# A change to a kernel

A Trainium2 kernel in raw Bass. Each change is traced through the code before it is run; then its result is given, and at the end why.

## The inputs

From the reference program:

~~~python
D_MODEL = 1024
BATCH = 1
SEQ = 512
DEPTH = 2
CHUNK = 64
Q_BLOCK = 128
D_MIX = D_MODEL
MLA_HEADS = 8
QK_NOPE = 64
QK_ROPE = 32
V_DIM = 64
Q_LORA = 256
KV_LORA = 128
ROPE_THETA = 10000.0
SGU_GROUPS = 4
SGU_GROUP_DIM = 64
SGU_WIDTH = SGU_GROUPS * SGU_GROUP_DIM
SGU_BLOCK = 128
LRU_HEADS = 4
LRU_HEAD_DIM = 64
LRU_WIDTH = LRU_HEADS * LRU_HEAD_DIM
CONV_W = 4
LRU_C = 8.0
D_IN = Q_LORA + KV_LORA + QK_ROPE + 2 * SGU_WIDTH + 2 * LRU_WIDTH
IN_SPLITS = (Q_LORA,
             Q_LORA + KV_LORA,
             Q_LORA + KV_LORA + QK_ROPE,
             Q_LORA + KV_LORA + QK_ROPE + SGU_WIDTH,
             Q_LORA + KV_LORA + QK_ROPE + 2 * SGU_WIDTH,
             Q_LORA + KV_LORA + QK_ROPE + 2 * SGU_WIDTH + LRU_WIDTH)
D_FF = 2816
N_EXPERTS = 8
TOP_K = 2
D_FF_EXPERT = 1408
N_DENSE = (DEPTH + 1) // 2
N_MOE = DEPTH // 2
NEG_INF = -1e30
kernel_name = "hybrid_mla_sgu_rglru_moe_trunk"
~~~

The reference program's inputs, by name, type and shape:

~~~text
x: float32 [1, 512, 1024]
c: float32 [1, 1024]
w_mod: float32 [2, 1024, 6144]
b_mod: float32 [2, 6144]
pre_mix_g: float32 [2, 1024]
post_mix_g: float32 [2, 1024]
w_in: float32 [2, 1024, 1440]
q_norm_g: float32 [2, 256]
w_uq: float32 [2, 256, 768]
kv_norm_g: float32 [2, 128]
w_ukv: float32 [2, 128, 1024]
sgu_ln_g: float32 [2, 256]
sgu_ln_b: float32 [2, 256]
sgu_w: float32 [2, 4, 128, 128]
sgu_b: float32 [2, 4, 128]
conv_w: float32 [2, 4, 256]
conv_b: float32 [2, 256]
lru_wa: float32 [2, 4, 64, 64]
lru_ba: float32 [2, 256]
lru_wx: float32 [2, 4, 64, 64]
lru_bx: float32 [2, 256]
lru_lambda: float32 [2, 256]
w_o: float32 [2, 1024, 1024]
pre_ffn_g: float32 [2, 1024]
post_ffn_g: float32 [2, 1024]
ffn_w_gate: float32 [1, 1024, 2816]
ffn_w_up: float32 [1, 1024, 2816]
ffn_w_down: float32 [1, 2816, 1024]
moe_router: float32 [1, 1024, 8]
moe_w_gate: float32 [1, 8, 1024, 1408]
moe_w_up: float32 [1, 8, 1024, 1408]
moe_w_down: float32 [1, 8, 1408, 1024]
~~~

## The kernel

This version passes the check below. Parts that the changes do not touch are left out, as marked.

~~~python
from contextlib import ExitStack
import numpy as np
import concourse.bass as bass
from concourse import mybir
F32 = mybir.dt.float32
F32R = mybir.dt.float32r
I32 = mybir.dt.int32
U32 = mybir.dt.uint32
ALU = mybir.AluOpType
ACT = mybir.ActivationFunctionType
AX = mybir.AxisListType
P = 128
L = 2
S = 512
T = S // P
D = 1024
KD = D // P
HEADS, NOPE, ROPE, VD = 8, 64, 32, 64
QL, KVL = 256, 128
HALF = ROPE // 2
QKR = QL + KVL + ROPE
SGU, LRU = 256, 256
NEG = -1e30
SCALE = (NOPE + ROPE) ** -0.5
FF, FFE, E = 2816, 1408, 8
NB = FFE // P
UNIT = 2048
RAWS, SPLS, MRAWS = 4, 3, 6
MAXT = 16
MAXI, MAX2, MAXF = 15, 7, 11
HP = P // 2
ROWS2 = P + HP
NEVER = 1e9
MORE_THAN = ((0, P + HP, 3 * P, NEVER), (P, 2 * P + HP))
MORE_THAN_0 = ((-1, P, 2 * P, 3 * P), (NEVER, NEVER))
SCRATCH_TILES = 19
POOL_MODS = (5, 9)
MOD_AFTER = {0: 5, 2: 6, 4: 7, 6: 8}
MODC = 6 * D // 512
GROUPS = [list(range(0, 6)), list(range(6, 12)), list(range(12, 18)), list(range(18, 22))]
EW = [(0, 512), (512, 512), (1024, 384)]
SCORE_AT = ((5, 384), (6, 0), (5, 0), (4, 0))
SCORE_ORDER = (1, 0, 2, 3)
TURN_BANK = (3, 7)
EU = 4 * len(EW) + (NB + 1) // 2
def plan():
    units = []
    def mod(m):
        for kh in range(2):
            units.append(("mod", m // MODC, m % MODC, kh))
# ... lines 51 to 53 left out
        for part in range(3):
# ... lines 55 to 78 left out
UNITS = plan()
WEIGHTS = [r for r, u in enumerate(UNITS) if u[0] != "mod"]
MODS = [r for r, u in enumerate(UNITS) if u[0] == "mod"]
SB = len(WEIGHTS)
W_IN = [WEIGHTS.index(UNITS.index(("win", l, 0, 0))) for l in range(L)]
W_O = [WEIGHTS.index(UNITS.index(("wo", l, 0, 1))) for l in range(L)]
W_FF = WEIGHTS.index(UNITS.index(("gate", 0, 0, 0)))
def build(nc, a, out):
    with ExitStack() as ctx:
        place = [16512]
        def at(name, offset, shape, dt=F32):
            return nc.alloc_sbuf_tensor_at(name, shape, dt, offset=offset)
        def region(size):
            o = place[0]
            place[0] += size
            return o
        X_, RAW_, HT_, SPL_ = region(16384), region(32768), region(32768), region(49152)
        W_ = region(57856)
        x = at("x", X_, [P, T, D])
        raw = at("raw", RAW_, [P, RAWS, UNIT])
        spl = at("spl", SPL_, [P, SPLS, 2, UNIT], F32R)
# ... lines 100 to 126 left out
        mraw = at("mraw", RAW_, [P, MRAWS, UNIT])
        hTf = at("hTf", HT_, [P, KD, S])
        xgT = at("xgT0", HT_ + 16384, [P, 2, KD, P], F32R)
        xhT = at("xhT", HT_ + 16384 + 8192, [P, KD, 2, HP], F32R)
# ... lines 131 to 137 left out
        aT = at("aT0", W_ + 31232, [P, 2, NB, P], F32R)
        ahT = at("ahT", W_ + 42496, [P, NB, 2, HP], F32R)
# ... lines 140 to 142 left out
        def little(name, shape, dt=F32):
            n = int(np.prod(shape[1:])) * 4
            o = small[0]
            small[0] += (n + 31) // 32 * 32
            return at(name, o, shape, dt)
# ... lines 148 to 176 left out
        def keep(name, shape, dt=F32):
            return at(name, region((int(np.prod(shape[1:])) * 4 + 31) // 32 * 32), shape, dt)
        gp = keep("gp", [P, 3, D])
        ACC_ = place[0]
# ... lines 181 to 215 left out
        ps = ctx.enter_context(nc.psum_tensor("ps", [P, 8, 512], F32))
        tiles_dram = nc.dram_tensor("scratch", ((SCRATCH_TILES + 3) * P, D), F32).ap()
        scratch = tiles_dram[0:SCRATCH_TILES * P, :]
        def sem(name):
            return ctx.enter_context(nc.semaphore(name))
# ... lines 221 to 223 left out
        mod_read, hi_ready, lo_ready, w_used, mod_ps, mod_out = map(sem, (
            "mod_read", "hi_ready", "lo_ready", "w_used", "mod_ps", "mod_out"))
# ... lines 226 to 251 left out
        thr_ready, half_ready = sem("thr_ready"), sem("half_ready")
        pick_ready, first_ps, first_full, first_hi = map(sem, ("pick_ready", "first_ps", "first_full", "first_hi"))
        share_ready, ym_ready, scaled, x_final = map(sem, ("share_ready", "ym_ready", "scaled", "x_final"))
        def of_tiles(name):
            return [sem(name + "_a"), sem(name + "_b")]
        xg_dma, xg_ps, xg_full, xg_hi, xg_ready = map(of_tiles, ("xg_dma", "xg_ps", "xg_full", "xg_hi", "xg_ready"))
        e_silu, e_mul, aT_ps, aT_hi, aT_ready, ye_ev, ye_dma = map(of_tiles, (
            "e_silu", "e_mul", "aT_ps", "aT_hi", "aT_ready", "ye_ev", "ye_dma"))
        yg_dma = [sem(f"yg_dma{t}") for t in range(T)]
        gate_low, gate_sum, up_low, up_sum, ye_low = map(sem, ("gate_low", "gate_sum", "up_low", "up_sum", "ye_low"))
# ... lines 262 to 277 left out
        def score(i):
            bank, c0 = SCORE_AT[i]
            return ps[:, bank, c0:c0 + P * (i + 1)]
        def xn_of(s):
            return xnf if s == 2 else xn
        def height(b):
            return HP if b else P
        def unit_size(j):
            return 4 * EW[j // 4][1] if j < 4 * len(EW) else min(2, NB - 2 * (j - 4 * len(EW))) * D
        def mod_done(m, kh):
            before = sum(c < m for c in POOL_MODS)
            return (pool_read, 2 * before + kh + 1) if m in POOL_MODS else (mod_read, 2 * (m - before) + kh + 1)
        def size_of(u):
            _, k, w = src_of(u)
            return k * w
        def counts(eng):
            n = eng.value_load(eti[0:1, 0:1], min_val=3, max_val=MAXI)
            n2 = eng.value_load(eti[0:1, 1:2], min_val=1, max_val=MAX2)
            return n, n2, eng.value_load(eti[0:1, 2:3], min_val=2, max_val=2 * MAX2)
        block = ctx.enter_context(nc.Block())
        @block.sync
        def _(eng):
# ... lines 300 to 329 left out
                    seen.append((lo_ready, weights))
                if r == 1:
                    eng.dma_start(x[:], a["x"][0].rearrange("(t p) d -> p t d", p=P)).then_inc(x_dma, 16)
                if r == RAWS - 1:
                    parameters()
            def unit(i, e, j):
                if i is None:
                    eng.wait_ge(lo_ready, SB - RAWS + j + 1)
                else:
                    eng.wait_ge(lo_ready, i * EU + (SB + j - MRAWS + 1))
                dst = mraw[:, j % MRAWS, :]
                if j < 4 * len(EW):
                    c0, w = EW[j // 4]
                    name = "moe_w_gate" if j % 4 < 2 else "moe_w_up"
                    kh = j % 2
                    src = a[name][0][bass.ds(e, 1) if i is not None else slice(0, 1), 512 * kh:512 * kh + 512, c0:c0 + w].rearrange(
                        "a (k p) n -> p (a k) n", p=P)
                    dst = dst[:, 0:4 * w].rearrange("p (k n) -> p k n", k=4)
                else:
                    f = 2 * (j - 4 * len(EW))
                    k = min(2, NB - f)
                    src = a["moe_w_down"][0].rearrange("e f n -> (e f) n")[bass.ds(e * FFE + P * f, P * k), :].rearrange(
                        "(k p) n -> p k n", p=P)
                    dst = dst[:, 0:k * D].rearrange("p (k n) -> p k n", k=k)
                eng.dma_start(dst, src).then_inc(mraw_full[j % MRAWS], 16)
            def expert(at):
                return eng.value_load(eti[0:1, bass.ds(at, 1)], min_val=0, max_val=E - 1)
# ... lines 357 to 384 left out
        def _(eng):
# ... lines 386 to 444 left out
            def sgu_mask(l):
                eng.wait_ge(sw_cp, l + 1)
                g.affine_select(out=sguw[:], in_=sguw[:], compare_op=ALU.is_ge, fill=0.0, base=0,
                                pattern=[[0, 4], [1, P]], channel_multiplier=-1).then_inc(sw_ready, 1)
# ... lines 449 to 479 left out
            def item(i, pair, row, next_row, next_pair, pairs_done):
# ... lines 481 to 484 left out
                        xg_dma[b], 16)
                for b in range(2 if pair else 1):
                    eng.wait_ge(scat_dma, 16 * 2 * T)
                    eng.wait_ge(*((ye_ev[0], i + 1) if b == 0 else (ye_ev[1], pairs_done)))
                    g.dma_start(tiles_dram[bass.ds(row + P * b, height(b)), :], ye[b][0:height(b), :]).then_inc(
                        ye_dma[b], 16)
                eng.wait_ge(xg_ready[0], i + 2)
                if next_pair:
                    eng.wait_ge(xg_ready[1], pairs_done + 1)
                eng.wait_ge(lo_ready, i * EU + (SB + EU + 2))
                eng.wait_ge(ye_dma[0], i * 16 + 16)
                if pair:
                    eng.wait_ge(ye_dma[1], pairs_done * 16)
                eng.sem_inc(ye_free, 1)
            with eng.Fori(0, n2) as i:
                item(i * 2, False, n2 * ROWS2 + i * P, i * ROWS2, True, i)
                item(i * 2 + 1, True, i * ROWS2, n2 * ROWS2 + i * P + P, False, i + 1)
            with eng.Fori(n4, n) as k:
                item(k, False, k * P + n2 * HP, k * P + n2 * HP + P, False, None)
# ... lines 504 to 509 left out
        def _(eng):
            mm = nc.tensor.matmul
            def mm3(o, lhs, rhs, start, stop):
                (lh, ll), (rh, rl) = lhs, rhs
                mm(o, lh, rh, start=start, stop=False)
                mm(o, lh, rl, start=False, stop=False)
                return mm(o, ll, rh, start=False, stop=stop)
            def unit_of(s, k, w):
                v = spl[:, s % SPLS, :, 0:k * w].rearrange("p h (k n) -> p h k n", k=k)
                return lambda kk, c0, n: (v[:, 0, kk, c0:c0 + n], v[:, 1, kk, c0:c0 + n])
            def hi_lo(t, k, c0, n):
                return t[:, 0, k, c0:c0 + n], t[:, 1, k, c0:c0 + n]
            def tr(o, i):
                return nc.tensor.transpose(o, i, ident[:])
# ... lines 524 to 539 left out
            def prenorm(s):
                if s:
                    eng.wait_ge(x_upd, T * s)
                for t in range(T):
                    eng.wait_ge(xn_ready, T * s + t + 1)
                    for k in range(KD):
                        last = tr(ps[:, k, P * t:P * t + P], xn_of(s)[:, t, P * k:P * k + P])
                        if t == T - 1:
                            last.then_inc(xT_ps, 1)
            def in_proj(l, part, kh):
                w, bank0, done = ((512, 0, zc_ps), (512, 4, zb_ps), (QKR, 0, za_ps))[part]
                s = W_IN[l] + 2 * part + kh
                u = unit_of(s, 4, w)
                eng.wait_ge(lo_ready, s + 1)
                if part == 0 and kh == 0:
                    for t0 in (0, 2):
                        for kk in range(4):
                            eng.wait_ge(hT_ready, KD * 2 * l + max(kk + 1, t0 + 2))
                            for t in (t0, t0 + 1):
                                last = mm3(ps[:, t, :], u(kk, P * t, P), hi_lo(hT, kk, 0, S), kk == 0, False)
                    last.then_inc(w_used, 1)
                    return
                if part == 2 and kh == 0:
# ... lines 563 to 630 left out
            def queries(l, h):
                n = HEADS * l + h
                if n:
                    eng.wait_ge(q_ev, n)
                if l == 0 and h - 3 in MOD_AFTER:
                    eng.wait_ge(mod_out, MOD_AFTER[h - 3] + 1)
                for k in range(2):
                    last = mm(ps[:, 0, :], wuq[:, k, h, :], qT[:, k, :], start=(k == 0), stop=(k == 1))
                last.then_inc(q_ps, 1)
            def keys(l, h):
                n = HEADS * l + h
                if n:
                    eng.wait_ge(k_ev, n)
                if h == 0:
                    eng.wait_ge(yT_ready, 8 * l + 1)
                mm(ps[0:NOPE, 1, :], wukv[:, h, 0:NOPE], qT[:, 2, :], start=True, stop=True).then_inc(k_ps, 1)
            def scores(l, h):
                n = HEADS * l + h
                eng.wait_ge(q_ev, n + 1)
                eng.wait_ge(k_ev, n + 1)
                if h == 0:
                    eng.wait_ge(v_ready, l + 1)
                    eng.wait_ge(v2_ready, l + 1)
                else:
                    eng.wait_ge(exp_ready, T * n)
                for i in SCORE_ORDER:
                    mm(score(i), qb[:, h % 2, P * i:P * (i + 1)], kb[:, h % 2, 0:P * (i + 1)], start=True,
                       stop=True).then_inc(s_ps, 1)
            def turn(l, h, i):
                n = HEADS * l + h
                eng.wait_ge(pn_ready, T * n + i + 1)
                if T * n + i >= 2:
                    eng.wait_ge(pt_ev, T * n + i - 1)
                for j in range(i + 1):
                    last = tr(ps[:, TURN_BANK[i % 2], P * j:P * j + P], pr[:, i, P * j:P * j + P])
                last.then_inc(pt_ps, 1)
            def values(l, h):
                n = HEADS * l + h
                eng.wait_ge(pt_ev, T * (n + 1))
                if h % 2 == 0:
                    eng.wait_ge(yT_ready, 8 * l + 4 + h // 2)
                o = 64 * (h % 2)
                for j in range(T):
                    last = mm(ps[o:o + 64, 2, P * j:S], vb[:, j, VD * h:VD * h + VD], pT[:, j, P * j:S],
                              start=(j == 0), stop=True, skip_group_check=True)
                last.then_inc(o_ps, 1)
# ... lines 677 to 705 left out
            def out_tile(l, n, i, t):
                u = unit_of(W_O[l] + 2 * n + i, 4, 512)
                for kk in range(4):
                    last = mm3(ps[:, 2 * t + n, :], hi_lo(yT, 4 * (1 - i) + kk, P * t, P), u(kk, 0, 512),
                               i == 0 and kk == 0, i == 1 and kk == 3)
                return last
# ... lines 712 to 728 left out
            def dense():
                s, m, downs = W_FF, 10, 0
                for g, blocks in enumerate(GROUPS):
# ... lines 732 to 763 left out
                    for n in range(2):
                        for f0 in range(blocks[0], blocks[-1] + 1, step):
                            u = unit_of(s, step, 512)
                            eng.wait_ge(lo_ready, s + 1)
                            for t in range(T):
# ... lines 769 to 776 left out
                                if t < 3 and f0 + step > blocks[-1]:
                                    last.then_inc(dn_ps, 1)
                            last.then_inc(w_used, 1)
                            s += 1
                            if f0 == blocks[0]:
# ... lines 782 to 788 left out
                for t in range(T):
                    for n in range(2):
                        u = unit_of(s + n, step, 512)
                        if t == 0:
                            eng.wait_ge(lo_ready, s + n + 1)
                        for i in range(step):
                            if t == 0 and n == 0:
# ... lines 796 to 798 left out
                        if t == 3:
                            last.then_inc(w_used, 1)
                        elif n == 1:
                            last.then_inc(dn_ps, 1)
# ... lines 803 to 821 left out
            def turn_rows(b):
                for k in range(KD):
                    if b:
                        last = nc.tensor.transpose(ps[:, 2, HP * k:HP * k + HP], xg[1][0:HP, P * k:P * k + P],
                                                   ident[0:HP, 0:HP])
                    else:
                        last = tr(ps[:, k // 4, P * (k % 4):P * (k % 4) + P], xg[0][:, P * k:P * k + P])
                last.then_inc(xg_ps[b], 1)
            def mm2(o, both, weight, start, stop):
                wh, wl = weight
                mm(o, both, wh, start=start, stop=False)
                return mm(o, both, wl, start=False, stop=stop)
            def item(i, h, next_pair):
                tiles = 1 if h is None else 2
                count = (i, h)
                def product(b, o, whole, half, k, weight, start, stop):
                    if b:
                        return mm2(o, half[:, k].rearrange("p h q -> p (h q)"), weight, start, stop)
                    return mm3(o, hi_lo(whole, k, 0, P), weight, start, stop)
                def unit(j, k, w):
                    eng.wait_ge(lo_ready, i * EU + (SB + j + 1))
                    return unit_of(SB + j, k, w)
                def turn_act(c):
                    bank = (4, 5, 0)[c]
                    for b in range(tiles):
                        eng.wait_ge(e_mul[b], count[b] * 3 + (c + 1))
                    for b in range(tiles):
                        for q in range(EW[c][1] // P):
                            if b:
                                last = nc.tensor.transpose(ps[:, bank + 2, HP * q:HP * q + HP],
                                                           acte[1][0:HP, P * q:P * q + P], ident[0:HP, 0:HP])
                            else:
                                last = tr(ps[:, bank, P * q:P * q + P], acte[0][:, P * q:P * q + P])
                        last.then_inc(aT_ps[b], 1)
                for c, (c0, w) in enumerate(EW):
                    for part in range(2):
                        for kh in range(2):
                            u = unit(4 * c + 2 * part + kh, 4, w)
                            for b in range(tiles):
                                if c + part + kh == 0:
                                    eng.wait_ge(xg_ready[b], count[b] + 1)
                                if c and kh == 0:
                                    eng.wait_ge(e_mul[b] if part else (e_silu[0], gate_sum)[b], count[b] * 3 + c)
                                for kk in range(4):
                                    k = 4 * kh + kk
                                    last = product(b, ps[:, 2 * b + part, 0:w], xgT, xhT, k, u(kk, 0, w),
                                                   k == 0, k == KD - 1)
                            last.then_inc(w_used, 1)
                        if c and part == 0:
                            if c == 1:
                                eng.wait_ge(ye_free, i + 1)
                            turn_act(c - 1)
                for j in range(4 * len(EW), EU):
                    f0 = 2 * (j - 4 * len(EW))
                    step = min(2, NB - f0)
                    u = unit(j, step, D)
                    for b in range(tiles):
                        eng.wait_ge(aT_ready[b], count[b] * 3 + (3 if f0 >= 8 else 2))
                        for q in range(step):
                            for h in range(2):
                                last = product(b, ps[:, 4 + 2 * b + h, :], aT, ahT, f0 + q, u(q, 512 * h, 512),
                                               f0 + q == 0, f0 + q == NB - 1)
                    last.then_inc(w_used, 1)
                    if f0 == 0:
                        turn_act(2)
                    if f0 == 2:
                        for b in range(tiles):
                            eng.wait_ge(aT_ready[b], count[b] * 3 + 3)
                        eng.wait_ge(xg_dma[0], i * 16 + 16)
                        if next_pair is not None:
                            eng.wait_ge(xg_dma[1], next_pair * 16 + 16)
                        for b in range(1 if next_pair is None else 2):
# ... lines 894 to 940 left out
        def _(eng):
            A = nc.scalar.activation
            chain = [0]
            def link(ins):
                chain[0] += 1
                ins.then_inc(act_chain, 1)
                eng.wait_ge(act_chain, chain[0])
            def hi(s):
                r = WEIGHTS[s]
                n = size_of(UNITS[r])
                eng.wait_ge(raw_full[r % RAWS], 16 * (r // RAWS + 1))
                if s >= SPLS:
                    eng.wait_ge(w_used, s - SPLS + 1)
                A(spl[:, s % SPLS, 0, 0:n], raw[:, r % RAWS, 0:n], ACT.Copy).then_inc(hi_ready, 1)
            def root(out_, in_, scale, e):
                return A(out_, in_, ACT.Sqrt, scale=scale, bias=eps[:, e:e + 1])
            def post_stat(s, t, y, junk):
                link(A(junk, y, ACT.Square, accum_out=ss[:, t:t + 1]))
                root(rms[:, t:t + 1], ss[:, t:t + 1], 1.0 / D, 0).then_inc(pss, 1)
            def pre_stat(s, t):
                if s:
                    eng.wait_ge(x_upd, T * (s - 1) + t + 1)
                elif t == 0:
                    eng.wait_ge(x_dma, 16)
                link(A(xn_of(s)[:, t, :], x[:, t, :], ACT.Square, accum_out=ss[:, t:t + 1]))
                root(rms[:, t:t + 1], ss[:, t:t + 1], 1.0 / D, 0).then_inc(rms_ready, 1)
            def update(s, tile):
                for t in range(T):
                    tile(t)
                    if t:
                        pre_stat(s + 1, t - 1)
                pre_stat(s + 1, T - 1)
# ... lines 973 to 986 left out
            def tile_hi(k, bank):
                A(yT[:, 0, k, :], ps[:, bank, :], ACT.Copy).then_inc(yT_hi, 1)
            def mixer(l):
# ... lines 990 to 1034 left out
                def keys(h):
                    n = HEADS * l + h
                    eng.wait_ge(k_ps, n + 1)
                    if h >= 2:
                        eng.wait_ge(s_ps, T * (n - 1))
                    A(kb[0:NOPE, h % 2, :], ps[0:NOPE, 1, :], ACT.Copy).then_inc(k_ev, 1)
                def weights(h, i):
                    n = HEADS * l + h
                    eng.wait_ge(nm_ready, n + 1)
                    if h:
                        eng.wait_ge(pt_ps, T * (n - 1) + i + 1)
                    A(pr[:, i, 0:P * (i + 1)], score(i), ACT.Exp, scale=SCALE, bias=am[:, 1, h % 4, i:i + 1],
                      accum_out=st8[:, 2, 4 * (h % 2) + i:4 * (h % 2) + i + 1]).then_inc(exp_ready, 1)
                def turned(h, i):
                    n = HEADS * l + h
                    if h:
                        eng.wait_ge(o_ps, n)
                    eng.wait_ge(pt_ps, T * n + i + 1)
                    w = P * (i + 1)
                    A(pT[:, 0:i + 1, P * i:w], ps[:, TURN_BANK[i % 2], 0:w].rearrange("p (j q) -> p j q", j=i + 1),
                      ACT.Copy).then_inc(pt_ev, 1)
# ... lines 1056 to 1081 left out
                else:
                    for j in range(2):
                        eng.wait_ge(mraw_full[j], 16)
                        eng.wait_ge(w_used, SB + j - SPLS + 1)
                        for q in range(2):
                            c = slice(D * q, D * q + D)
                            A(spl[:, (SB + j) % SPLS, 0, c], mraw[:, j, c], ACT.Copy).then_inc(half_ready, 1)
                def tile(t):
                    eng.wait_ge(*((wo_ps, 6 * l + 4 + t) if t < 3 else (w_used, W_O[l] + 4)))
                    post_stat(2 * l, t, ps[:, 2 * t:2 * t + 2, :], xn[:, t, :].rearrange("p (n c) -> p n c", n=2))
                update(2 * l, tile)
            def dense():
                s, f = W_FF, 0
                def evict(w_end):
                    eng.wait_ge(*w_end)
                    if f >= 2:
                        eng.wait_ge(act_mul, f - 1)
                    A(sgf[:, f % 2, :], ps[:, 2 * (f % 2), :], ACT.Silu).then_inc(silu_ready, 1)
                    eng.wait_ge(act_mul, f + 1)
                    A(act[:, 0, f % 6, :], actf[:, f % 2, :], ACT.Copy).then_inc(act_hi, 1)
                for g, blocks in enumerate(GROUPS):
                    for c in range(blocks[0] // 2, blocks[-1] // 2 + 1):
                        hi(s + 2)
                        evict((gu_ps, c + 1))
                        f += 1
                        hi(s + 3)
                        evict((w_used, s + 2))
                        f += 1
                        s += 2
                    for i in range(4 if g < 3 else 1):
                        hi(s + 2)
                        s += 1
                def tile(t):
                    eng.wait_ge(dn_ev, 24 + t + 1)
                    post_stat(1, t, yf[:, t, :], xnf[:, t, :])
                update(1, tile)
                hi(s + 2)
            def experts():
                eng.wait_ge(gexp_in, 1)
                A(ge[:, 0, :], ge[:, 0, :], ACT.Exp).then_inc(gexp, 1)
                def part(i, j):
                    eng.wait_ge(mraw_full[j % MRAWS], i * (16 * EU // MRAWS) + 16 * (j // MRAWS + 1))
                    eng.wait_ge(w_used, i * EU + (SB + j - SPLS + 1))
                    w = unit_size(j % EU)
                    for q in range(2):
                        c = slice(w // 2 * q, w // 2 * q + w // 2)
                        A(spl[:, (SB + j) % SPLS, 0, c], mraw[:, j % MRAWS, c], ACT.Copy).then_inc(half_ready, 1)
                def rows(b, count):
                    eng.wait_ge(xg_ps[b], count)
                    o = xhfull if b else xfull
                    for k in range(KD):
                        src = ps[:, 2, HP * k:HP * k + HP] if b else ps[:, k // 4, P * (k % 4):P * (k % 4) + P]
                        ins = A(o[:, k, :], src, ACT.Identity, scale=modn[:, 3, k:k + 1], bias=modn[:, 2, k:k + 1])
                    ins.then_inc(xg_full[b], 1)
                    eng.wait_ge(xg_full[b], count)
                    A(xhT[:, :, 0, :] if b else xgT[:, 0], o[:], ACT.Copy).then_inc(xg_hi[b], 1)
                def item(i, h, next_pair):
                    tiles = 1 if h is None else 2
                    count = (i, h)
                    def silu(c):
                        eng.wait_ge(w_used, i * EU + (SB + 4 * c + 2))
                        w = EW[c][1]
                        if c:
                            eng.wait_ge(e_mul[0], i * 3 + c)
                        A(sge[0][:, 0:w], ps[:, 0, 0:w], ACT.Silu).then_inc(e_silu[0], 1)
                        if tiles == 2:
                            if c:
                                eng.wait_ge(e_mul[1], h * 3 + c)
                            A(sge[1][0:HP, 0:w], ps[HP:P, 2, 0:w], ACT.Copy).then_inc(gate_low, 1)
                    def silu_half(c):
                        eng.wait_ge(gate_sum, h * 3 + (c + 1))
                        w = EW[c][1]
                        A(sge[1][0:HP, 0:w], sge[1][0:HP, 0:w], ACT.Silu).then_inc(e_silu[1], 1)
                    def up_half(c):
                        eng.wait_ge(w_used, i * EU + (SB + 4 * c + 4))
                        w = EW[c][1]
                        A(acte[1][0:HP, 0:w], ps[HP:P, 3, 0:w], ACT.Copy).then_inc(up_low, 1)
                    def turned(c):
                        w = EW[c][1]
                        for b in range(tiles):
                            eng.wait_ge(aT_ps[b], count[b] * 3 + (c + 1))
                            if b:
                                A(ahT[:, 4 * c:4 * c + w // P, 0, :],
                                  ps[:, (6, 7, 2)[c], 0:w // 2].rearrange("p (f q) -> p f q", q=HP),
                                  ACT.Copy).then_inc(aT_hi[1], 1)
                            else:
                                A(aT[:, 0, 4 * c:4 * c + w // P, :].rearrange("p f q -> p (f q)"),
                                  ps[:, (4, 5, 0)[c], 0:w], ACT.Copy).then_inc(aT_hi[0], 1)
                    for j in range(2, EU + 2):
                        if j == 15:
# ... lines 1172 to 1176 left out
                            silu_half(j // 4 - 1)
                        if tiles == 2 and j in (6, 10, 14):
                            up_half(j // 4 - 1)
                        if j in (8, 12):
                            turned(j // 4 - 2)
                        if j == 16:
                            rows(0, i + 2)
                        if j == 17 and next_pair is not None:
                            rows(1, next_pair + 1)
                    eng.wait_ge(w_used, i * EU + (SB + EU))
                    eng.wait_ge(ye_free, i + 1)
                    A(ye[0][:].rearrange("p (h c) -> p h c", h=2), ps[:, 4:6, :], ACT.Copy).then_inc(ye_ev[0], 1)
                    if tiles == 2:
                        A(ye[1][0:HP, :].rearrange("p (h c) -> p h c", h=2), ps[HP:P, 6:8, :],
                          ACT.Copy).then_inc(ye_low, 1)
                for q in range(2):
                    eng.wait_ge((first_full, xg_full[0])[q], 1)
                    k = slice(4 * q, 4 * q + 4)
                    A(xgT[:, 0, k], xfull[:, k], ACT.Copy).then_inc((first_hi, xg_hi[0])[q], 1)
                eng.wait_ge(tab_ready, 1)
                n, n2, n4 = counts(eng)
# ... lines 1198 to 1202 left out
                for t in range(T + 1):
                    if t < T:
                        eng.wait_ge(yg_dma[t], 32)
                        A(ym[:, t, :], yg[:, t, 0, :], ACT.Copy, scale=gt[:, 0, t:t + 1]).then_inc(share_ready, 1)
                    if t:
                        eng.wait_ge(ym_ready, t)
# ... lines 1209 to 1215 left out
            eng.wait_ge(col_ps, 1)
            A(colp[:], ps[:, 0, 0:2 * P].rearrange("p (a b) -> p a b", a=2)[:, :, 0:96], ACT.Copy).then_inc(col_ready, 1)
            eng.wait_ge(xn_scale, 1)
            for t in range(T):
                A(xn[:, t, :], x[:, t, :], ACT.Copy, scale=rinv[:, t:t + 1]).then_inc(xn_ready, 1)
            eng.wait_ge(col_ready, 1)
            link(A(sp[:, 0], lcol[:, 3], ACT.Abs))
# ... lines 1223 to 1236 left out
        def _(eng):
            V = nc.vector
            chain = [0]
            def link(ins):
                chain[0] += 1
                ins.then_inc(dve_chain, 1)
                eng.wait_ge(dve_chain, chain[0])
            def after(ins, s, v):
                ins.then_inc(s, 1)
                eng.wait_ge(s, v)
            def lo(s):
                r = WEIGHTS[s]
                n = size_of(UNITS[r])
                eng.wait_ge(hi_ready, s + 1)
                V.tensor_tensor(spl[:, s % SPLS, 1, 0:n], raw[:, r % RAWS, 0:n],
                                spl[:, s % SPLS, 0, 0:n].bitcast(F32), ALU.subtract).then_inc(lo_ready, 1)
            def mod_half(m, kh):
                v = acc[:, m % 2, :]
# ... lines 1255 to 1269 left out
            def mod_sum(m):
                for kh in range(2):
                    mod_half(m, kh)
# ... lines 1273 to 1290 left out
            def pre_tile(s, t):
                eng.wait_ge(rms_ready, T * s + t + 1)
                link(V.reciprocal(rinv[:, t:t + 1], rms[:, t:t + 1]))
                V.tensor_scalar(xn_of(s)[:, t, :], x[:, t, :], rinv[:, t:t + 1], None, ALU.mult).then_inc(
                    xn_ready, 1)
            def post_tile(s, t, y, slot, tmp):
                eng.wait_ge(pss, T * s + t + 1)
                link(V.reciprocal(rinv[:, t:t + 1], rms[:, t:t + 1]))
                link(V.scalar_tensor_tensor(out=tmp[:, t % 2, :].rearrange("p (n c) -> p n c", n=2), in0=y,
                                            scalar=rinv[:, t:t + 1],
                                            in1=gp[:, slot, :].rearrange("p (n c) -> p n c", n=2),
                                            op0=ALU.mult, op1=ALU.mult))
                V.tensor_tensor(x[:, t, :], x[:, t, :], tmp[:, t % 2, :], ALU.add).then_inc(x_upd, 1)
# ... lines 1304 to 1320 left out
            def tile_lo(l, i, k, src):
                eng.wait_ge(yT_hi, 8 * l + i + 1)
                V.tensor_tensor(yT[:, 1, k, :], src, yT[:, 0, k, :].bitcast(F32), ALU.subtract).then_inc(yT_ready, 1)
            def mixer(l):
# ... lines 1325 to 1394 left out
                def norm(t):
                    eng.wait_ge(qs_ready, T * l + t + 1)
                    link(V.reciprocal(st8[:, 0, t:t + 5:4], st8[:, 1, t:t + 5:4]))
                    V.tensor_scalar(zq[:, t, 0:QL], zq[:, t, 0:QL], st8[:, 0, t:t + 1], None, ALU.mult)
                    V.tensor_scalar(zq[:, t, QL:QL + KVL], zq[:, t, QL:QL + KVL], st8[:, 0, 4 + t:5 + t], None,
                                    ALU.mult).then_inc(zqn_ready, 1)
# ... lines 1401 to 1428 left out
                def queries(h):
                    n = HEADS * l + h
                    eng.wait_ge(q_ps, n + 1)
                    if h >= 2:
                        eng.wait_ge(s_ps, T * (n - 1))
                    V.tensor_tensor(qb[:, h % 2, :], ps[:, 0, :], cs[:], ALU.mult).then_inc(q_ev, 1)
                def maxima(h):
                    n = HEADS * l + h
                    for i, count in zip(SCORE_ORDER, (1, 3, 3, 4)):
                        eng.wait_ge(s_ps, T * n + count)
                        ins = V.memset(score(i)[0:64, P * i + 64:P * i + P], NEG)
                    link(ins)
                    for i in range(T):
                        ins = V.reduce_max(am[:, 0, h % 4, i:i + 1], score(i), AX.X)
                    link(ins)
                    V.tensor_scalar(am[:, 1, h % 4, :], am[:, 0, h % 4, :], -SCALE, None, ALU.mult).then_inc(
                        nm_ready, 1)
                def normalise(h):
                    n = HEADS * l + h
                    eng.wait_ge(exp_ready, T * (n + 1))
                    link(V.reciprocal(am[:, 0, h % 4, :], st8[:, 2, 4 * (h % 2):4 * (h % 2) + 4]))
                    for i in range(T):
                        p = pr[:, i, 0:P * (i + 1)]
                        V.tensor_scalar(p, p, am[:, 0, h % 4, i:i + 1], None, ALU.mult).then_inc(pn_ready, 1)
# ... lines 1453 to 1477 left out
                if l == 0:
                    for i in range(2):
                        lo(W_FF + i)
                else:
                    for j in range(2):
                        o = spl[:, (SB + j) % SPLS]
                        for q in range(2):
                            c = slice(D * q, D * q + D)
                            eng.wait_ge(half_ready, 2 * j + q + 1)
                            ins = V.tensor_tensor(o[:, 1, c], mraw[:, j, c], o[:, 0, c].bitcast(F32), ALU.subtract)
                        ins.then_inc(lo_ready, 1)
            def dense():
                s, f, m, downs = W_FF, 0, 10, 0
                def evict(w_end):
                    eng.wait_ge(*w_end)
                    eng.wait_ge(silu_ready, f + 1)
                    after(V.tensor_tensor(actf[:, f % 2, :], sgf[:, f % 2, :], ps[:, 2 * (f % 2) + 1, :], ALU.mult),
                          act_mul, f + 1)
                    eng.wait_ge(act_hi, f + 1)
                    V.tensor_tensor(act[:, 1, f % 6, :], actf[:, f % 2, :], act[:, 0, f % 6, :].bitcast(F32),
                                    ALU.subtract).then_inc(act_ready, 1)
                def down_evict(g, n, w_last):
                    for t in range(T):
                        eng.wait_ge(*((dn_ps, 6 * g + 3 * n + t + 1) if t < 3 else (w_used, w_last)))
                        o = yf[:, t, 512 * n:512 * n + 512]
                        if g:
                            V.tensor_tensor(o, ps[:, 4 + t, :], o, ALU.add).then_inc(dn_ev, 1)
                        else:
                            V.tensor_copy(o, ps[:, 4 + t, :]).then_inc(dn_ev, 1)
                for g, blocks in enumerate(GROUPS):
                    for c in range(blocks[0] // 2, blocks[-1] // 2 + 1):
                        lo(s + 2)
                        evict((gu_ps, c + 1))
                        f += 1
                        if 2 * c > blocks[0]:
                            mod_evict(m - 1, 4)
                        mod_sum(m)
                        m += 1
                        lo(s + 3)
                        evict((w_used, s + 2))
                        f += 1
                        s += 2
                    if g == 3:
                        break
                    for i in range(4):
                        lo(s + 2)
                        s += 1
                        if i == 0:
                            mod_evict(m - 1, 0)
                            mod_sum(m)
                            m += 1
                        if i == 1:
                            down_evict(g, 0, s)
                        if i == 2:
                            mod_evict(m - 1, 0)
                    down_evict(g, 1, s)
                lo(s + 2)
                for t in range(T + 2):
                    if t < T:
                        eng.wait_ge(*((dn_ps, 18 + t + 1) if t < 3 else (w_used, s + 2)))
                        o = yf[:, t, :].rearrange("p (n c) -> p n c", n=2)
                        V.tensor_tensor(o, ps[:, 2 * t:2 * t + 2, :], o, ALU.add).then_inc(dn_ev, 1)
                    if t == T - 1:
                        mod_evict(m - 1, 0)
                    if 1 <= t <= T:
                        eng.wait_ge(dn_ev, 24 + t)
                        post_tile(1, t - 1, yf[:, t - 1, :].rearrange("p (n c) -> p n c", n=2), 1, tmpf)
                    if t >= 2:
                        pre_tile(2, t - 2)
                lo(s + 3)
            def route():
# ... lines 1549 to 1564 left out
                V.tensor_tensor(msk[:, 0:T], oh[:, 0], oh[:, 1], ALU.add).then_inc(msk_ready, 1)
                V.tensor_tensor(ge[:, 0, :], mx8[:, :, 1], mx8[:, :, 0], ALU.subtract).then_inc(gexp_in, 1)
                eng.wait_ge(pos_ps, 1)
                rank = ps[:, 2, 0:T * E].rearrange("p (t e) -> p t e", t=T)
# ... lines 1569 to 1617 left out
                link(V.reciprocal(gt[:, 0, :], ge[:, 1, :]))
                link(V.tensor_tensor(gt[:, 1, :], gt[:, 0, :], ge[:, 0, :], ALU.mult))
            def experts():
                def part(i, j):
                    w = unit_size(j % EU)
                    o = spl[:, (SB + j) % SPLS]
                    for q in range(2):
                        c = slice(w // 2 * q, w // 2 * q + w // 2)
                        eng.wait_ge(half_ready, i * (2 * EU) + (2 * j + q + 1))
                        ins = V.tensor_tensor(o[:, 1, c], mraw[:, j % MRAWS, c], o[:, 0, c].bitcast(F32), ALU.subtract)
                    ins.then_inc(lo_ready, 1)
                def rows(b, count):
                    eng.wait_ge(xg_hi[b], count)
                    o, full_ = (xhT[:, :, 1, :], xhfull) if b else (xgT[:, 1], xfull)
                    V.tensor_tensor(o, full_[:], (xhT[:, :, 0, :] if b else xgT[:, 0]).bitcast(F32),
                                    ALU.subtract).then_inc(xg_ready[b], 1)
                def item(i, h, next_pair):
                    tiles = 1 if h is None else 2
                    count = (i, h)
                    def multiply(c):
                        eng.wait_ge(w_used, i * EU + (SB + 4 * c + 4))
                        w = EW[c][1]
                        eng.wait_ge(e_silu[0], i * 3 + (c + 1))
                        if c:
                            eng.wait_ge(aT_ps[0], i * 3 + c)
                        V.tensor_tensor(acte[0][:, 0:w], sge[0][:, 0:w], ps[:, 1, 0:w], ALU.mult).then_inc(e_mul[0], 1)
                    def gate_half(c):
                        w = EW[c][1]
                        eng.wait_ge(gate_low, h * 3 + (c + 1))
                        V.tensor_tensor(sge[1][0:HP, 0:w], ps[0:HP, 2, 0:w], sge[1][0:HP, 0:w], ALU.add).then_inc(
                            gate_sum, 1)
                    def multiply_half(c):
                        w = EW[c][1]
                        o = acte[1][0:HP, 0:w]
                        eng.wait_ge(up_low, h * 3 + (c + 1))
                        V.tensor_tensor(o, ps[0:HP, 3, 0:w], o, ALU.add).then_inc(up_sum, 1)
                        eng.wait_ge(up_sum, h * 3 + (c + 1))
                        eng.wait_ge(e_silu[1], h * 3 + (c + 1))
                        V.tensor_tensor(o, sge[1][0:HP, 0:w], o, ALU.mult).then_inc(e_mul[1], 1)
                    def turned(c):
                        w = EW[c][1]
                        f = slice(4 * c, 4 * c + w // P)
                        for b in range(tiles):
                            eng.wait_ge(aT_hi[b], count[b] * 3 + (c + 1))
                            if b:
                                V.tensor_tensor(ahT[:, f, 1, :],
                                                ps[:, (6, 7, 2)[c], 0:w // 2].rearrange("p (f q) -> p f q", q=HP),
                                                ahT[:, f, 0, :].bitcast(F32), ALU.subtract).then_inc(aT_ready[1], 1)
                            else:
                                V.tensor_tensor(aT[:, 1, f, :],
                                                ps[:, (4, 5, 0)[c], 0:w].rearrange("p (f q) -> p f q", q=P),
                                                aT[:, 0, f, :].bitcast(F32), ALU.subtract).then_inc(aT_ready[0], 1)
                    for j in range(2, EU + 2):
                        if j in (6, 10, 14):
# ... lines 1672 to 1695 left out
                for q in range(2):
                    eng.wait_ge((first_hi, xg_hi[0])[q], 1)
                    k = slice(4 * q, 4 * q + 4)
                    ins = V.tensor_tensor(xgT[:, 1, k], xfull[:, k], xgT[:, 0, k].bitcast(F32), ALU.subtract)
                ins.then_inc(xg_ready[0], 1)
                n, n2, n4 = counts(eng)
                with eng.Fori(0, n2) as i:
# ... lines 1703 to 1765 left out
def tables():
    pos = np.arange(S, dtype=np.float32)
    inv = np.float32(10000.0) ** (-np.arange(0, ROPE, 2, dtype=np.float32) / np.float32(ROPE))
    ang = (pos[:, None] * inv[None, :]).astype(np.float32)
    cos, sin = np.cos(ang), np.sin(ang)
    cs = np.concatenate([np.ones((NOPE, S), np.float32), cos.T, cos.T, -sin.T, sin.T]).astype(np.float32)
    trig = np.stack([cos, sin]).reshape(2, T, P, HALF).transpose(2, 0, 1, 3)
    return {"cs_table": np.ascontiguousarray(cs), "trig_table": np.ascontiguousarray(trig.astype(np.float32))}
def kernel(**inputs):
    from concourse import bacc
    from concourse.bass_utils import run_bass_kernel_spmd
    nc = bacc.Bacc("TRN2", target_bir_lowering=False, num_devices=1)
    arrays = {name: np.ascontiguousarray(v) for name, v in inputs.items()} | tables()
    args = {name: nc.dram_tensor(f"in_{name}", v.shape, mybir.dt.from_np(v.dtype), kind="ExternalInput").ap()
            for name, v in arrays.items()}
    out = nc.dram_tensor("out", (1, S, D), F32, kind="ExternalOutput").ap()
    build(nc, args, out)
    r = run_bass_kernel_spmd(nc, [{f"in_{name}": v for name, v in arrays.items()}], core_ids=[0])
    return r.results[0]["out"]
~~~

## The check

Each version is built for the chip and then run in the instruction-level simulator with its race detector on. The run must end, and the outputs must be finite and agree with the reference within bounds. A version can fail by a data race, a semaphore race, a deadlock, NaN or inf, wrong values, a read of memory that it has not written, or a refusal by the build. The simulator fills memory that was never written with NaN and refuses most reads of bytes that still belong to an earlier tile.

## Change 1, to the kernel above

~~~diff
--- before.py
+++ after.py
@@ -336,7 +336,7 @@
                 if i is None:
                     eng.wait_ge(lo_ready, SB - RAWS + j + 1)
                 else:
-                    eng.wait_ge(lo_ready, i * EU + (SB + j - MRAWS + 1))
+                    eng.wait_ge(lo_ready, i * (2 * EU) + (SB + 2 * (j - MRAWS + 1)))
                 dst = mraw[:, j % MRAWS, :]
                 if j < 4 * len(EW):
                     c0, w = EW[j // 4]
@@ -491,7 +491,7 @@
                 eng.wait_ge(xg_ready[0], i + 2)
                 if next_pair:
                     eng.wait_ge(xg_ready[1], pairs_done + 1)
-                eng.wait_ge(lo_ready, i * EU + (SB + EU + 2))
+                eng.wait_ge(lo_ready, i * (2 * EU) + (SB + 2 * EU + 4))
                 eng.wait_ge(ye_dma[0], i * 16 + 16)
                 if pair:
                     eng.wait_ge(ye_dma[1], pairs_done * 16)
@@ -838,9 +838,8 @@
                     if b:
                         return mm2(o, half[:, k].rearrange("p h q -> p (h q)"), weight, start, stop)
                     return mm3(o, hi_lo(whole, k, 0, P), weight, start, stop)
-                def unit(j, k, w):
-                    eng.wait_ge(lo_ready, i * EU + (SB + j + 1))
-                    return unit_of(SB + j, k, w)
+                def half_there(j, q):
+                    eng.wait_ge(lo_ready, i * (2 * EU) + (SB + 2 * j + q + 1))
                 def turn_act(c):
                     bank = (4, 5, 0)[c]
                     for b in range(tiles):
@@ -856,17 +855,20 @@
                 for c, (c0, w) in enumerate(EW):
                     for part in range(2):
                         for kh in range(2):
-                            u = unit(4 * c + 2 * part + kh, 4, w)
-                            for b in range(tiles):
-                                if c + part + kh == 0:
-                                    eng.wait_ge(xg_ready[b], count[b] + 1)
-                                if c and kh == 0:
-                                    eng.wait_ge(e_mul[b] if part else (e_silu[0], gate_sum)[b], count[b] * 3 + c)
-                                for kk in range(4):
-                                    k = 4 * kh + kk
-                                    last = product(b, ps[:, 2 * b + part, 0:w], xgT, xhT, k, u(kk, 0, w),
-                                                   k == 0, k == KD - 1)
-                            last.then_inc(w_used, 1)
+                            j = 4 * c + 2 * part + kh
+                            u = unit_of(SB + j, 4, w)
+                            for q in range(2):
+                                half_there(j, q)
+                                for b in range(tiles):
+                                    if c + part + kh + q == 0:
+                                        eng.wait_ge(xg_ready[b], count[b] + 1)
+                                    if c and kh + q == 0:
+                                        eng.wait_ge(e_mul[b] if part else (e_silu[0], gate_sum)[b], count[b] * 3 + c)
+                                    for kk in (2 * q, 2 * q + 1):
+                                        k = 4 * kh + kk
+                                        last = product(b, ps[:, 2 * b + part, 0:w], xgT, xhT, k, u(kk, 0, w),
+                                                       k == 0, k == KD - 1)
+                                last.then_inc(w_used, 1)
                         if c and part == 0:
                             if c == 1:
                                 eng.wait_ge(ye_free, i + 1)
@@ -874,14 +876,17 @@
                 for j in range(4 * len(EW), EU):
                     f0 = 2 * (j - 4 * len(EW))
                     step = min(2, NB - f0)
-                    u = unit(j, step, D)
-                    for b in range(tiles):
-                        eng.wait_ge(aT_ready[b], count[b] * 3 + (3 if f0 >= 8 else 2))
-                        for q in range(step):
-                            for h in range(2):
-                                last = product(b, ps[:, 4 + 2 * b + h, :], aT, ahT, f0 + q, u(q, 512 * h, 512),
-                                               f0 + q == 0, f0 + q == NB - 1)
-                    last.then_inc(w_used, 1)
+                    u = unit_of(SB + j, step, D)
+                    parts = [(q, h) for q in range(step) for h in range(2)]
+                    for q in range(2):
+                        half_there(j, q)
+                        for b in range(tiles):
+                            if q == 0:
+                                eng.wait_ge(aT_ready[b], count[b] * 3 + (3 if f0 >= 8 else 2))
+                            for f, h in parts[step * q:step * q + step]:
+                                last = product(b, ps[:, 4 + 2 * b + h, :], aT, ahT, f0 + f, u(f, 512 * h, 512),
+                                               f0 + f == 0, f0 + f == NB - 1)
+                        last.then_inc(w_used, 1)
                     if f0 == 0:
                         turn_act(2)
                     if f0 == 2:
@@ -1121,9 +1126,9 @@
                 A(ge[:, 0, :], ge[:, 0, :], ACT.Exp).then_inc(gexp, 1)
                 def part(i, j):
                     eng.wait_ge(mraw_full[j % MRAWS], i * (16 * EU // MRAWS) + 16 * (j // MRAWS + 1))
-                    eng.wait_ge(w_used, i * EU + (SB + j - SPLS + 1))
                     w = unit_size(j % EU)
                     for q in range(2):
+                        eng.wait_ge(w_used, i * (2 * EU) + (SB + 2 * (j - SPLS) + (2 if j == 2 else q + 1)))
                         c = slice(w // 2 * q, w // 2 * q + w // 2)
                         A(spl[:, (SB + j) % SPLS, 0, c], mraw[:, j % MRAWS, c], ACT.Copy).then_inc(half_ready, 1)
                 def rows(b, count):
@@ -1139,7 +1144,7 @@
                     tiles = 1 if h is None else 2
                     count = (i, h)
                     def silu(c):
-                        eng.wait_ge(w_used, i * EU + (SB + 4 * c + 2))
+                        eng.wait_ge(w_used, i * (2 * EU) + (SB + 8 * c + 4))
                         w = EW[c][1]
                         if c:
                             eng.wait_ge(e_mul[0], i * 3 + c)
@@ -1153,7 +1158,7 @@
                         w = EW[c][1]
                         A(sge[1][0:HP, 0:w], sge[1][0:HP, 0:w], ACT.Silu).then_inc(e_silu[1], 1)
                     def up_half(c):
-                        eng.wait_ge(w_used, i * EU + (SB + 4 * c + 4))
+                        eng.wait_ge(w_used, i * (2 * EU) + (SB + 8 * c + 8))
                         w = EW[c][1]
                         A(acte[1][0:HP, 0:w], ps[HP:P, 3, 0:w], ACT.Copy).then_inc(up_low, 1)
                     def turned(c):
@@ -1183,7 +1188,7 @@
                             rows(0, i + 2)
                         if j == 17 and next_pair is not None:
                             rows(1, next_pair + 1)
-                    eng.wait_ge(w_used, i * EU + (SB + EU))
+                    eng.wait_ge(w_used, i * (2 * EU) + (SB + 2 * EU))
                     eng.wait_ge(ye_free, i + 1)
                     A(ye[0][:].rearrange("p (h c) -> p h c", h=2), ps[:, 4:6, :], ACT.Copy).then_inc(ye_ev[0], 1)
                     if tiles == 2:
@@ -1484,8 +1489,8 @@
                         for q in range(2):
                             c = slice(D * q, D * q + D)
                             eng.wait_ge(half_ready, 2 * j + q + 1)
-                            ins = V.tensor_tensor(o[:, 1, c], mraw[:, j, c], o[:, 0, c].bitcast(F32), ALU.subtract)
-                        ins.then_inc(lo_ready, 1)
+                            V.tensor_tensor(o[:, 1, c], mraw[:, j, c], o[:, 0, c].bitcast(F32), ALU.subtract).then_inc(
+                                lo_ready, 1)
             def dense():
                 s, f, m, downs = W_FF, 0, 10, 0
                 def evict(w_end):
@@ -1624,8 +1629,8 @@
                     for q in range(2):
                         c = slice(w // 2 * q, w // 2 * q + w // 2)
                         eng.wait_ge(half_ready, i * (2 * EU) + (2 * j + q + 1))
-                        ins = V.tensor_tensor(o[:, 1, c], mraw[:, j % MRAWS, c], o[:, 0, c].bitcast(F32), ALU.subtract)
-                    ins.then_inc(lo_ready, 1)
+                        V.tensor_tensor(o[:, 1, c], mraw[:, j % MRAWS, c], o[:, 0, c].bitcast(F32),
+                                        ALU.subtract).then_inc(lo_ready, 1)
                 def rows(b, count):
                     eng.wait_ge(xg_hi[b], count)
                     o, full_ = (xhT[:, :, 1, :], xhfull) if b else (xgT[:, 1], xfull)
@@ -1635,7 +1640,7 @@
                     tiles = 1 if h is None else 2
                     count = (i, h)
                     def multiply(c):
-                        eng.wait_ge(w_used, i * EU + (SB + 4 * c + 4))
+                        eng.wait_ge(w_used, i * (2 * EU) + (SB + 8 * c + 8))
                         w = EW[c][1]
                         eng.wait_ge(e_silu[0], i * 3 + (c + 1))
                         if c:
~~~

### Trace

1. The diff, in order.
 - Sync `unit`: the `lo_ready` threshold that protects `mraw` slot j % 6.
 - Gpsimd `item`: the `lo_ready` threshold before `ye_free`.
 - PE: `unit` becomes `half_there`. The gate/up loop and the down loop each run in two halves, with `w_used` incremented per half. They touch `spl`, `ps` banks 0 to 7, `xgT`, `xhT`, `aT` and `ahT`.
 - ACT `part`: the `w_used` wait moves inside the q loop, with a case for j == 2.
 - ACT `silu`, `up_half` and the wait at the item's end: `w_used` rescaled.
 - DVE end of mixer(1) and DVE `part`: one `lo_ready` increment per half.
 - DVE `multiply`: `w_used` rescaled.

2. Constants. EW widths are 512, 512, 384 and NB = 11, so EU = 12 + 6 = 18. `unit_size`: units 0 to 7 hold 2048, units 8 to 11 hold 4*384 = 1536, units 12 to 16 hold 2048, and unit 17 holds 1024. SPLS = 3, so unit j takes the `spl` slot of unit j-3.

3. Producer counts of `lo_ready`. Units 0 and 1 in mixer(1) now bring SB to SB+4. Item 0's `part` covers j = 2 to 19, 36 increments, ending at SB+40. The gpsimd wait at i = 0 is SB+36+4 = SB+40, which matches. For i = 1 it is SB+76, and the producers give 40+36 = 76. It closes.

4. Sync `unit` with a register i. Loading j = 6 into slot 0 needs unit 0's low part finished: SB+2*(6-5) = SB+2, the second half of unit 0. For j = 5 at i = 1 it is SB+36, the second half of item 0's unit 17. It closes. The i None branch keeps SB-RAWS+j+1; for j = 0 to 3 this reaches at most SB, before the doubled counts. Which j are called with None is in lines left out.

5. PE counts. After half q of unit j, `w_used` = SB+2j+q+1, so an item adds 36. `silu(c)` needs units to 4c+1: 2*(4c+2) = 8c+4. `up_half` and `multiply` need units to 4c+3: 8c+8. The item's end needs 2*18 = 36. All agree with the diff.

6. Do the PE halves match the converted halves? Gate with w = 512: half 0 is kk 0 and 1, columns 0 to 1023 of 2048. With w = 384: kk 0 and 1 cover 0 to 767 of 1536. Down with step 2: `parts[0:2]` is (0,0),(0,1), columns 0 to 1023; `parts[2:4]` is the rest. Unit 17: step 1, `parts[0:1]` reads 0 to 511 and `parts[1:2]` reads 512 to 1023, and the halves are 512 wide. `half_there` waits SB+2j+q+1, which is exactly that half. The start and stop flags still follow k and f0+f, with each bank's order kept. Closed.

7. Waits dropped or moved on PE: `xg_ready` is taken at c+part+kh+q == 0 for both tiles, and `e_silu`/`gate_sum`/`e_mul` at kh+q == 0. `aT_ready` is taken at q == 0 of each down unit. Each comes before the first matmul that needs it.

8. ACT `part` for unit j overwrites the high half of the slot. Does the wait cover all columns written? At j = 2: SB+2*(-1)+2 = SB, every half of the predecessor, for both q. In item i ≥ 1 the predecessor of j = 2 is unit 17 (1024 wide) and the new half 0 is 1024 wide, so the special case waits for both its halves. At j = 3: q = 0 waits SB+1, the predecessor is unit 0, both 2048 wide; columns 0 to 1023 were read by its half 0. Covered.

9. Shrinking sizes: j = 8 (1536) over unit 5 (2048). Half 0 writes 0 to 767, inside the old half 0. Half 1 writes 768 to 1535 after SB+6, so after both halves. j = 17 over 14 writes 0 to 511, then 512 to 1023 after both. Covered.

10. Growing sizes: j = 12, 13, 14 (2048) over units 9, 10, 11 (1536). Take j = 13, q = 0: c = 0 to 1023, and the wait is SB+2*10+1 = SB+21. That value is reached when unit 10's half 0 (columns 0 to 767) has been consumed. Unit 10's half 1 reads kk = 2 at columns 768 to 1151 and kk = 3 at 1152 to 1535, and signals SB+22. The slots are the same: (SB+13) % 3 = (SB+10) % 3. So ACT writes columns 768 to 1023 of the high plane while the PE may still read them.

11. Does another wait order it? `mraw_full[1]` for j = 13 follows a load gated by unit 7's low half, long before. `silu(2)` waits SB+20, and `turned(1)` at j = 12 waits for transposes issued after unit 9; both stop short of unit 10. `up_half(2)` waits SB+24, but runs at j = 14 and only for pairs. Some ACT dispatch lines in the item loop are left out, yet the printed steps between `part(12)` and `part(13)` carry nothing about unit 10's second half. PE half 1 of unit 10 waits only `lo_ready` SB+22, long met, and nothing of unit 13.

12. The low plane has the same gap: DVE waits `half_ready` for unit 13's half 0, which inherits only ACT's SB+21, then writes 0 to 1023 of plane 1. Unit 10's half 1 reads plane 1 as `rl`. For j = 12, `silu(2)` or `turned(1)` might cover it depending on the hidden order; for j = 14 the printed wait is SB+23, again one half short of unit 11. The three engines run independent streams, so only these semaphores order them.

13. Could a deadlock come first? `part(j)` waits only for halves of unit j-3, which the PE can consume from data already made. No cycle appears in the printed lines.

14. Weighing: the counts are consistently doubled and the halves line up within a unit. The half-by-half release assumes that a slot's new half lies within its old one, which fails from 1536 to 2048. The `j == 2` case covers the 1024-wide unit, not the 1536-wide ones. The expected first failure is the unordered write of `spl` columns 768 to 1023 by ACT (then DVE) against the PE's reads of the previous unit's second half, in the first item. Wrong values could follow, but the race is met first.

Verdict before the run: it fails with a data race (chance of passing: 5 in 100).

### Result

The version failed with a data race.

~~~text
RaceCondition: Single-core race (core 0)
WRITE(spl_51) without proper synchronization with prior op READ(spl_51) which is DVE instruction #927, but this WRITE is only synchronized with DVE instructions through #926.
Prior Instruction I-10153 : DVE TensorTensor wait:S[half_ready]>=R[DVE_tmp_10150] out=[dt.float32r@spl_51_set+11008:[[12288, 128], [1, 768]]] in=[dt.float32@mraw_78_set+6912:[[12288, 128], [1, 768]], dt.float32@spl_51_set+8960:[[12288, 128], [1, 768]]] op=AluOpType.subtract  update:S[lo_ready]++1
Current Instruction I-7618 : ACT Activation wait:S[w_used]>=R[Activation_tmp_7615] out=[dt.float32r@spl_51_set+8192:[[12288, 128], [1, 1024]]] in=[dt.float32@mraw_78_set:[[12288, 128], [1, 1024]], 0, 1, 0] func=ActivationFunctionType.Copy  update:S[half_ready]++1
  Fil
~~~

## Trying a fix

Step 10 found this fault; the message catches it at `j = 12`. I-7618, ACT, writes 1024 columns after `w_used` for unit 9's half 0 only. Its high plane at 8192 meets I-10153, DVE #927, reading 768 columns from 8960, unit 9's second half. The repair must wait for both predecessor halves.

~~~diff
--- before.py
+++ after.py
@@ -1129,5 +1129,5 @@
                     w = unit_size(j % EU)
                     for q in range(2):
-                        eng.wait_ge(w_used, i * (2 * EU) + (SB + 2 * (j - SPLS) + (2 if j == 2 else q + 1)))
+                        eng.wait_ge(w_used, i * (2 * EU) + (SB + 2 * (j - SPLS) + (2 if j in (2, 12, 13, 14) else q + 1)))
                         c = slice(w // 2 * q, w // 2 * q + w // 2)
                         A(spl[:, (SB + j) % SPLS, 0, c], mraw[:, j % MRAWS, c], ACT.Copy).then_inc(half_ready, 1)
~~~

Units 12, 13 and 14 now wait for SB+20, SB+22 and SB+24, so both halves of units 9, 10 and 11 have been converted and consumed. DVE inherits this through `half_ready`. These are the points the old whole-unit waits named, so no new cycle is expected; elsewhere each new half fits inside its predecessor's. The remaining risk is a left-out user of `lo_ready` or `w_used`, likely one near the initial `mraw` loads, still counting whole units. Chance of passing: 85 in 100.

The patched version passed the check.

The pass confirms the wait for both old halves; the patched version was not run on a chip. It cures the fault. It gives up the half-wise overlap at the first half of units 12 to 14. "must wait" is too strong: splitting that write at column 768 would serve too. "each new half fits inside" is false: unit 8's second half starts at 768, unit 5's at 1024. The forecast's "left-out user" was a guess.

## Why change 1 failed

By the code's slot reuse, a new half may be written only once every old half that shares a column with it has been released. Before the change, `w_used` for the whole of unit j-3 protected the slot. The values can go wrong on a chip too: the Trainium skill calls the engines unsynchronised, and the early write could replace high parts before the DVE subtraction or the PE read.

The trace in hindsight. Step 10 decided it. The message settles step 12's doubt for j = 12: neither `silu(2)` nor `turned(1)` protected that write. That doubt, and part of step 11, rested on left-out dispatch lines.

Step 9 is false in "after SB+6": for j = 8, q = 1 the wait is SB + 2*5 + 2 = SB+12; the conclusion holds. Step 11 is false in "`lo_ready` SB+22, long met": `w_used` SB+21 implies only `lo_ready` SB+21, so DVE's own half 1 may be pending. The trace thus missed DVE's read of the high plane as a victim.

Step 13's "waits only for halves of unit j-3" leaves out the `mraw_full` wait in `part`; no deadlock was reported, and the patched version ran to its end. Step 14's "against the PE's reads" names another pair than the reported one, ACT against DVE, though of the same cause. Its "a slot's new half lies within its old one" is stricter than the release needs: unit 8's second half breaks it safely, because by then both old halves are released.

To carry over. When a buffer slot is released in halves whose cut depends on the unit's width, compare the columns of the old and new halves at each change of width, and check every reader of the slot, the engine that makes the low part included.
